# A change to a kernel

A Trainium2 kernel in raw Bass. Each change is traced through the code before it is run; then its result is given, and at the end why.

## The inputs

From the reference program:

~~~python
D_MODEL = 1024
BATCH = 1
SEQ = 128
DEPTH = 2
DEC_BATCH = 1
DEC_SEQ = 256
PAST_LEN = 128
GRID_W = 64
N_EVEN = (DEPTH + 1) // 2
N_ODD = DEPTH // 2
EPS = 1e-6
GLA_HEADS = 4
GLA_DK = D_MODEL // 16
GLA_DV = D_MODEL // 8
GLA_RANK = 16
GLA_CHUNK = 64
GLA_GATE_TAU = 16.0
GMLP_GROUPS = 4
GMLP_DIM = D_MODEL // 8
GMLP_CHUNK = 128
ATT_HEADS = 8
ATT_KV_HEADS = 2
HEAD_DIM = D_MODEL // ATT_HEADS
Q_BLOCK = 128
ROPE_THETA = 10000.0
MOE_GROUPS = 4
MOE_PER_GROUP = 8
N_EXPERTS = MOE_GROUPS * MOE_PER_GROUP
MOE_TOPK = 2
D_EXPERT = D_MODEL // 4
GLA_QK_W = GLA_HEADS * GLA_DK
GLA_V_W = GLA_HEADS * GLA_DV
GMLP_W = GMLP_GROUPS * GMLP_DIM
EVEN_SPLITS = (GLA_QK_W, 2 * GLA_QK_W, 2 * GLA_QK_W + GLA_V_W, 2 * GLA_QK_W + 2 * GLA_V_W,
               2 * GLA_QK_W + 2 * GLA_V_W + GLA_RANK, 2 * GLA_QK_W + 2 * GLA_V_W + 2 * GLA_RANK,
               2 * GLA_QK_W + 2 * GLA_V_W + 2 * GLA_RANK + GMLP_W)
EVEN_MIX = GLA_V_W + GMLP_W
ATT_Q_W = ATT_HEADS * HEAD_DIM
~~~

The reference program's inputs, by name, type and shape:

~~~text
x_prompt: float32 [1, 128, 1024]
x_sample: float32 [1, 256, 1024]
state_gla: float32 [1, 1, 2, 4, 64, 128]
cache_k: float32 [1, 1, 128, 2, 128]
cache_v: float32 [1, 1, 128, 2, 128]
c: float32 [1, 1024]
c_ctx: float32 [1024]
w_mod: float32 [2, 1024, 6144]
b_mod: float32 [2, 6144]
norm1_g: float32 [2, 1024]
norm2_g: float32 [2, 1024]
w_in_even: float32 [1, 1024, 2592]
w_gate_up: float32 [1, 2, 16, 256]
b_gate_up: float32 [1, 2, 256]
gla_norm_g: float32 [1, 128]
w_spatial: float32 [1, 4, 128, 128]
b_spatial: float32 [1, 4, 128]
w_out_even: float32 [1, 1024, 1024]
w_in_odd: float32 [1, 1024, 1536]
q_norm_g: float32 [1, 128]
k_norm_g: float32 [1, 128]
w_out_odd: float32 [1, 1024, 1024]
w_router_group: float32 [2, 1024, 4]
b_router_group: float32 [2, 4]
w_router_expert: float32 [2, 1024, 32]
b_router_expert: float32 [2, 32]
w_exp_gate: float32 [2, 32, 1024, 256]
w_exp_up: float32 [2, 32, 1024, 256]
w_exp_down: float32 [2, 32, 256, 1024]
final_norm_g: float32 [1024]
~~~

## The kernel

This version passes the check below. Parts that the changes do not touch are left out, as marked.

~~~python
from contextlib import ExitStack
import numpy as np
import concourse.bass as bass
from concourse import mybir
P = 128
D = 1024
KC = D // P
NB = 3
T = NB * P
EPS = 1e-6
COLS = 512
RING = 6
# ... lines 13 to 17 left out
ATT_HEADS, KV_HEADS, HD = 8, 2, 128
N_EXP, PER_GROUP, MOE_GROUPS = 32, 8, 4
F_EXP = D // 4
PAIRS = N_EXP // 2
HALF = 64
MAX_ROUNDS = T // HALF
GRID_W = 64
# ... lines 25 to 27 left out
AX = mybir.AxisListType
# ... lines 29 to 33 left out
def shape_constants():
# ... lines 35 to 39 left out
        masks[:, n, :] = same & other
    pick = np.zeros((P, 2 + 2 * 32), np.float32)
    for j in range(4):
# ... lines 43 to 49 stand in the diff
    row = (t // GRID_W).astype(np.float32)[:, None] * inv
    col = (t % GRID_W).astype(np.float32)[:, None] * inv
    ang = np.concatenate([row, col], axis=-1)
    rope = np.stack([np.cos(ang), np.sin(ang)], axis=1).astype(np.float32)
    rope = np.ascontiguousarray(rope.reshape(2, P, 2, HD // 2).transpose(1, 0, 2, 3))
    return {
        "k_ident": np.eye(P, dtype=np.float32),
        "k_before": (i[:, None] < i[None, :]).astype(np.float32),
        "k_iota": np.broadcast_to(i.astype(np.float32), (P, P)).copy(),
        "k_masks": masks,
        "k_pick": pick,
# ... lines 61 to 72 stand in the diff
    for step in EVEN_PLAN:
        if step == "part":
            first.append(("mod", i))
# ... lines 76 to 84 stand in the diff
ROOTS = ["norm_0", "ln", "gla", "norm_1", "norm_2", "qk", "norm_3", "norm_4"]
TURNS = [0, "cat", 1, 2, 3]
EVEN_COLS = [0, 2 * QK_W, 2 * QK_W + V_W, 2 * QK_W + 2 * V_W + 2 * GLA_RANK + 512, 2 * QK_W + 2 * V_W + 2 * GLA_RANK]
A_COL = 2 * QK_W + 2 * V_W
def slot_of(j):
    return (j - len(FIRST)) % RING
def scaled(i):
    return MODS[i][1] // 2 in (1, 4)
def fills_of(j):
    return sum(slot_of(i) == slot_of(j) for i in range(j + 1))
def last_in(slot, upto):
    return max(j for j in range(upto) if slot_of(j) == slot)
def build(nc, d, outs):
    ctx = ExitStack()
    sems = {}
    def S(name):
        if name not in sems:
            sems[name] = ctx.enter_context(nc.semaphore(name))
        return sems[name]
    address = {}
    def sb(name, cols, dt=F32, parts=P):
        address[name] = (nc.sbuf_base + 31) // 32 * 32
        return ctx.enter_context(nc.sbuf_tensor(name, [parts, cols], dt))
    with ctx:
        ring = sb("ring", RING * 4096)
        x_t = sb("x", NB * D)
        h_t = sb("h", NB * D)
        ht_t = sb("ht", KC * T)
        gs_t = sb("shift_scale", 4 * D)
        gt_t = sb("gate_rows", 2 * D)
        ar = sb("arena", 11264)
        ident = sb("ident", P)
        before = sb("before", P)
        iota = sb("iota", P)
# ... lines 119 to 125 stand in the diff
        mod_rows = nc.dram_tensor("mod_rows", (2, 6, 2, D), F32, kind="Internal").ap()
        X = x_t[:, :].rearrange("p (b n) -> p b n", b=NB)
        H = h_t[:, :].rearrange("p (b n) -> p b n", b=NB)
        HT = ht_t[:, :].rearrange("p (k t) -> p k t", k=KC)
        GS = gs_t[:, :].rearrange("p (a s n) -> p a s n", a=2, s=2)
        GT = gt_t[:, :].rearrange("p (s n) -> p s n", s=2)
        RC = ring[:, :].rearrange("p (r k n) -> p r k n", r=RING, k=KC)
        RG = ring[:, :].rearrange("p (r e k n) -> p r e k n", r=RING, e=2, k=KC)
        RD = ring[:, :].rearrange("p (r e k n) -> p r e k n", r=RING, e=2, k=2)
        RS = ring[:, :].rearrange("p (r e n) -> p r e n", r=RING, e=2)
        def bank(b):
            return psum[:, b, :]
# ... lines 138 to 140 left out
        class View:
            def __init__(self, base):
                self.at, self.base = 0, base
            def __call__(self, cols, pattern=None, parts=P, **sizes):
# ... lines 145 to 154 left out
        att_max, att_sum = sm(24, "p (i h) -> p i h", i=6), sm(24, "p (i h) -> p i h", i=6)
        q_ms, q_rs, q_rt = sm(30), sm(30), sm(30)
        cond_silu = cond_t[:, :].rearrange("p (k m) -> p k m", m=32)
        vm = View(ar)
        mod_part = [vm(COLS) for _ in range(2)]
        front_row = [vm(COLS, parts=2) for _ in range(FRONT)]
# ... lines 161 to 164 left out
        ATT = ve(12 * P, "p (i t) -> p i t", i=12)
        V = ve(NB * 512, "p (b n) -> p b n", b=NB)
        SG = ve(NB * 512, "p (b n) -> p b n", b=NB)
# ... lines 168 to 173 stand in the diff
        EX = [H[:, :, :].rearrange("p b n -> p (b n)")[:, i * 1536:(i + 1) * 1536].rearrange("p (c t) -> p c t", c=4) for i in range(2)]
        MASKS_F32 = SG.rearrange("p b n -> p (b n)")[:, 0:len(LEVELS) * P]
        vz = View(gs_t)
        Z = vz(4 * T, "p (c t) -> p c t", c=4)
        EZ = vz(4 * T, "p (c t) -> p c t", c=4)
        AT = vz(T, parts=32)
        WGU = vz(512, parts=32)
# ... lines 181 to 184 left out
        vs = View(gt_t)
# ... lines 186 to 194 left out
        KT = vo(KV_HEADS * 4 * P, "p (g b t) -> p g b t", g=KV_HEADS, b=4)
# ... lines 196 to 204 left out
        QT = H[:, :, :].rearrange("p b n -> p (b n)").rearrange("p (h t) -> p h t", h=8)
        vg_ = View(gs_t)
        PR = [PR0.rearrange("p (h n) -> p h n", h=4), vg_(1536, "p (h n) -> p h n", h=4)]
        PT = vg_(1536, "p (k n) -> p k n", k=3)
        OT = HT
        vx = View(ar)
        XT = vx(KC * P, "p (k s) -> p k s", k=KC)
# ... lines 212 to 218 left out
        HTS = [vx(256, "p (k s) -> p k s", k=2) for _ in range(2)]
        WR = vx(KC * 36, "p (k n) -> p k n", k=KC)
        BR = vx(8)[0:36, 0:1]
        PW = [vx(NB * P, "p (b s) -> p b s", b=NB) for _ in range(2)]
        PP = [rounded(f"places_{v}", "arena", vx.at + v * NB * P, NB * P).rearrange("p (b s) -> p b s", b=NB) for v in range(2)]
# ... lines 224 to 247 left out
        H_LO = rounded("h_low", "h", 0, NB * D).rearrange("p (b n) -> p b n", b=NB)
# ... lines 249 to 264 left out
        def rest_buffers(i):
            slot = slot_of(CHUNKS.index(("mod", i)))
            return RC[:, slot, 0, :], RC[0:2, slot, 1, :]
# ... lines 268 to 270 left out
        def used_up(eng, j):
            name, n = CHUNKS[j]
            if name == "mod" and n < FRONT:
                eng.wait_ge(S("mod_part_ps"), n + 1)
            elif name == "mod":
                eng.wait_ge(S("rest_stored"), 16 * (n - FRONT + 1))
            elif name == "even_in":
                eng.wait_ge(S(("qk_ps", "v_ps", "g_ps", "vg_ps", "u_ps")[n]), (4, 3, 3, 3, 3)[n])
            elif name == "even_out":
                eng.wait_ge(S("even_out_ps"), NB * (n + 1))
            elif name == "odd_in":
                eng.wait_ge(S("odd_in_ps"), NB * ((2, 0, 1).index(n) + 1))
            else:
                eng.wait_ge(S("odd_out_ps"), NB * (n + 1))
        block = ctx.enter_context(nc.Block())
        @block.sync
        def _(sp):
            def load_chunk(j):
                sp.dma_start(RC[:, slot_of(j)], col_src(j)).then_inc(S(f"chunk_in_{slot_of(j)}"), 16)
            def load_experts(l, a, first_expert, slot):
                w = d[("w_exp_gate", "w_exp_up", "w_exp_down")[a]][l].rearrange("e (p k) n -> p e (k n)", p=P)
                sp.dma_start(RS[:, slot], w[:, bass.ds(first_expert, 2), :]).then_inc(S(f"moe{l}_in_{slot}"), 16)
            with nc.allow_non_contiguous_dma(reason="small vectors by channel"):
# ... lines 294 to 302 stand in the diff
                    sp.dma_start(X[:, 1:3, :], d["x_sample"][0].rearrange("(b p) n -> p b n", p=P)).then_inc(S("x_loaded"), 16)
                if j >= RING:
                    used_up(sp, j - RING)
                load_chunk(j)
            def experts(l, before_first):
                for u in range(2):
                    for a in range(3):
                        before_first(3 * u + a)
                        load_experts(l, a, 2 * u, 3 * u + a)
                R = rounds_of(sp, l)
                with sp.Fori(1, R * (PAIRS // 2)) as i:
                    for u in range(2):
                        first_expert = sp.snap(((i * 2 + u) % PAIRS) * 2)
                        multiplied = sp.snap(i * 2 + (u - 1))
                        down_multiplied = sp.snap(i * 4 + (2 * u - 2))
                        sp.wait_ge(S(f"moe{l}_gate_up"), multiplied)
                        sp.sem_inc(S("slots_freed"), 1)
                        load_experts(l, 0, first_expert, 3 * u)
                        load_experts(l, 1, first_expert, 3 * u + 1)
                        sp.wait_ge(S(f"moe{l}_down"), down_multiplied)
                        sp.sem_inc(S("slots_freed"), 1)
                        load_experts(l, 2, first_expert, 3 * u + 2)
# ... lines 325 to 343 stand in the diff
                pool.dma_start(dst, src).then_inc(S(sem), 16)
            def load_rows(u, part, dst, sem):
                n = dst.shape[1]
                l = u // 2
                src = mod_rows[l, 3 * (u % 2) + part[0]:3 * (u % 2) + part[1]].rearrange("a s n -> (a s n)")
                pool.dma_start(dst, src.rearrange("(o n) -> o n", o=1).broadcast_to([P, n])).then_inc(S(sem), 16)
# ... lines 350 to 361 left out
                load(b_spat, d["b_spatial"][0].rearrange("g t -> t g"))
            def store_mod(i, row, sem):
# ... lines 364 to 372 stand in the diff
            pool.memset(S1.rearrange("p a h v -> p (a h v)"), 0.0).then_inc(S("pool_zeros"), 1)
            pool.wait_ge(S("pool_zeros"), 2)
            for a in range(2):
# ... lines 376 to 391 stand in the diff
                    dst = outs["new_state_gla"][0, 0, a, hh::2].rearrange("c d v -> d c v")
                    pool.dma_start(dst, ST_OUT[64 * hh:64 * hh + 64, a]).then_inc(S("stored"), 16)
            pool.wait_ge(S("gla_out"), 3)
            load_rows(0, (2, 3), gt_t[:, :], "gate_in")
            load_router(0)
            pool.wait_ge(S("gla_gain_ready"), 1)
            load_rows(1, (0, 2), gs_t[:, :], "rows_in")
            def experts(l):
                u = 2 * l + 1
                pool.wait_ge(S("x_updated"), NB * u)
                load_rows(u, (2, 3), gt_t[:, :], "gate_in")
                pool.wait_ge(S("turned"), 6 * (TURNS.index(u) + 1))
                pool.wait_ge(S("h_top"), l + 1)
                pool.tensor_tensor(H_LO, H, H_HI, ALU.subtract).then_inc(S("h_split"), 1)
                R = rounds_of(pool, l)
                pool.wait_ge(S(f"moe{l}_xs_ps"), R * (PAIRS * 2) + 2)
                pool.sem_inc(S("rows_free"), 1)
# ... lines 409 to 420 stand in the diff
            pool.wait_ge(S("probs_t_used"), 6)
            load_rows(3, (0, 2), gs_t[:, :], "rows_in")
            load_router(1)
            pool.wait_ge(S("stored"), 16 * 6)
            experts(1)
# ... lines 426 to 432 left out
        def _(pe):
            def chunk(name, n):
                j = CHUNKS.index((name, n))
# ... lines 436 to 443 left out
            def project(to, b, w):
                for k in range(KC):
                    mm = pe.matmul(bank(to), HT[:, k, b * P:(b + 1) * P], w[:, k, :], start=(k == 0), stop=(k == KC - 1))
# ... lines 447 to 487 stand in the diff
                if i >= 1:
                    mod_sum(i - 1)
                if 2 <= i < 6:
                    spread(i - 2)
            mod_sum(FRONT - 1)
# ... lines 493 to 495 left out
            t.then_inc(S("sides_turned"), 1)
            pe.wait_ge(S("front_row_ready"), FRONT)
# ... lines 498 to 501 left out
            for c in range(4):
                for k in range(KC):
                    mm = pe.matmul(psum[:, c, 0:T], w[:, k, c * P:(c + 1) * P], HT[:, k, :], start=(k == 0), stop=(k == KC - 1))
                mm.then_inc(S("qk_ps"), 1)
            for k in range(KC):
                mm = pe.matmul(psum[0:32, 4, 0:T], WA[:, k, :], HT[:, k, :], start=(k == 0), stop=(k == KC - 1))
            mm.then_inc(S("decay_in_ps"), 1)
# ... lines 509 to 518 left out
            def scores(n):
# ... lines 520 to 525 left out
                for r in range(2):
                    rows = slice(64 * r, 64 * r + 64)
                    for i in range(6):
                        b, c = divmod(i, 2)
                        mm = pe.matmul(psum[:, 2 * r + i // 4, (i % 4) * P:(i % 4 + 1) * P], src[rows, 2 + c, b * P:(b + 1) * P],
                                       src[rows, c, b * P:(b + 1) * P], start=True, stop=True)
                mm.then_inc(S("scores_ps"), 1)
            mod = FRONT
            for step in EVEN_PLAN:
                if step == "part":
                    mod_products(mod)
                    continue
                if step == "sum":
                    mod_sum(mod)
                    mod += 1
                    continue
                if isinstance(step, int):
                    scores(step)
                    continue
                name, b = step[:-1], int(step[-1])
                before_it = {"g": "v", "vg": "g", "u": "vg"}[name]
                if b == 0:
                    w = chunk("even_in", {"g": 2, "vg": 3, "u": 4}[name])
# ... lines 549 to 555 stand in the diff
                    t = pe.transpose(psum[:, 4 + a, jc * P:(jc + 1) * P], E2[:, 2 + a, jc % 2, (jc // 2) * P:(jc // 2 + 1) * P], ident[:, :])
            t.then_inc(S("sides_turned"), 1)
            pe.wait_ge(S("kdt_ready"), 1)
            for a in range(2):
                for j in range(2):
                    blk = j if a == 0 else 2 * j
                    for h in range(GLA_HEADS):
                        c, r = divmod(h, 2)
                        mm = pe.matmul(psum[64 * r:64 * r + 64, 6 + a, (2 * j + c) * P:(2 * j + c + 1) * P],
                                       KDT[:, 4 * a + 2 * j + c, 64 * r:64 * r + 64], V[:, blk, h * P:(h + 1) * P], start=True, stop=True)
            mm.then_inc(S("state_ps"), 1)
            pe.wait_ge(S("att_merged"), 16)
            pe.wait_ge(S("states_ready"), 2)
            for b in range(NB):
                for h in range(GLA_HEADS):
                    c, r = divmod(h, 2)
                    to = psum[:, b, h * P:(h + 1) * P]
                    mm = pe.matmul(to, ATT[:, 6 * r + 2 * b + c, :], V[:, b, h * P:(h + 1) * P], start=True, stop=(b == 0))
                    if b > 0:
# ... lines 575 to 577 left out
                        mm = pe.matmul(to, E2[:, 1, c, (b - 1) * P:b * P], bwd, start=False, stop=True)
                mm.then_inc(S("gla_out"), 1)
# ... lines 580 to 589 left out
            def experts(l):
# ... lines 591 to 597 left out
                for k in range(KC):
                    mm = pe.matmul(psum[0:36, 6, 0:T], WR[:, k, :], HT[:, k, :], start=(k == 0), stop=(k == KC - 1))
                mm.then_inc(S("logits_ps"), 1)
# ... lines 601 to 609 left out
                for a in range(NB):
                    mm = pe.matmul(psum[:, 6, 96:128], ones[:, :], oh_sum[:, a, :], start=(a == 0), stop=(a == NB - 1))
                mm.then_inc(S("counts_ps"), 1)
                def gather(q, v, first=False):
# ... lines 614 to 616 left out
                    for half in range(2):
                        cols = slice(half * 512, (half + 1) * 512)
                        for b in range(NB):
                            pe.matmul(bank(half), PP[v][:, b, :], H_HI[:, b, cols], start=(b == 0), stop=False)
                            mm = pe.matmul(bank(half), PP[v][:, b, :], H_LO[:, b, cols], start=False, stop=(b == NB - 1))
                        mm.then_inc(M("xs_ps"), 1)
# ... lines 623 to 634 left out
                def combine(q, first=False):
                    pe.wait_ge(M("y_split"), q * 2 + 2)
                    pe.wait_ge(M("slots_t"), q + 1)
                    for c in range(6):
                        b, n = divmod(c, 2)
                        to = bank((6, 7, 4, 5, 6, 7)[c])
# ... lines 641 to 644 left out
                        pe.matmul(to, PPT[:, b, :], Y_LO[:, cols], start=False, stop=True).then_inc(M("back_ps"), 1)
                def pair(q, v, first=False):
# ... lines 647 to 651 left out
                    for k in range(KC):
                        for e in range(2):
                            mm = pe.matmul(psum[64 * e:64 * e + 64, 2, :], XT[:, k, 64 * e:64 * e + 64], RG[:, 3 * v:3 * v + 2, e, k, :],
                                           start=(k == 0), stop=(k == KC - 1))
                    mm.then_inc(M("gate_up"), 1)
# ... lines 657 to 669 left out
                    for n in range(2):
                        for k in range(2):
                            for e in range(2):
                                mm = pe.matmul(psum[64 * e:64 * e + 64, 4 + n, :], HTS[v][:, k, 64 * e:64 * e + 64],
                                               RD[:, 3 * v + 2, e, k, n * 512:(n + 1) * 512], start=(k == 0), stop=(k == 1))
                        mm.then_inc(M("down"), 1)
# ... lines 676 to 682 left out
                R = rounds_of(pe, l)
                with pe.Fori(1, R * (PAIRS // 2)) as i:
                    for v in range(2):
                        pair(i * 2 + v, v)
                combine(R * PAIRS - 1)
            experts(0)
# ... lines 689 to 691 left out
            for i, n in enumerate((2, 0, 1)):
                w = chunk("odd_in", n)
# ... lines 694 to 696 left out
                    project((6 + 3 * i + b) % 8, b, w).then_inc(S("odd_in_ps"), 1)
            pe.wait_ge(S("odd_small"), 16 * 5)
            pe.wait_ge(S("qkv_ready"), 9)
# ... lines 700 to 705 stand in the diff
                if b == 2:
                    pe.wait_ge(S("q_t_ready"), 2)
                    pe.wait_ge(S("k_t_ready"), 2)
# ... lines 709 to 716 left out
            def att_scores(i):
                b, g = divmod(i, 2)
                pe.wait_ge(S("exps_ready"), i)
                if i == 0:
                    pe.wait_ge(S("q_t_ready"), 6)
                    pe.wait_ge(S("k_t_ready"), 4)
                keys = KT[:, g, 0:1, :] if b == 0 else KT[:, g, 1:4, :]
                for hh in range(4):
                    mm = pe.matmul(psum[:, hh, 0:keys.shape[1] * P], QT[:, 4 * g + hh, b * P:(b + 1) * P], keys, start=True, stop=True)
                mm.then_inc(S("att_scores_ps"), 1)
            att_scores(0)
            for i in range(6):
# ... lines 729 to 742 left out
                for kb in range(blocks):
# ... lines 744 to 747 left out
                    mm = pe.matmul(bank(7), vals, PT[:, kb, :], start=(kb == 0), stop=(kb == blocks - 1))
                mm.then_inc(S("probs_t_used"), 1)
# ... lines 750 to 755 left out
        def att_out(act, i):
            b, g = divmod(i, 2)
            act.wait_ge(S("probs_t_used"), i + 1)
            act.copy(OT[:, 4 * g:4 * g + 4, b * P:(b + 1) * P], bank(7).rearrange("p (h t) -> p h t", h=4)).then_inc(S("att_out_ready"), 1)
        @block.scalar
        def _(act):
# ... lines 762 to 764 left out
            def norm_squares(u):
                if u == 0:
                    act.wait_ge(S("x_loaded"), 32)
                for b in range(NB):
                    if u > 0:
                        act.wait_ge(S("x_updated"), NB * (u - 1) + b + 1)
                    a = act.activation(H[:, b, :], X[:, b, :], ACT.Square, accum_out=ss[:, b:b + 1])
                a.then_inc(S("squares"), 1)
            def inverse_root(tag, v, y):
                n = ROOTS.index(tag) + 1
                act.wait_ge(S("mean_squares"), n)
                act.activation(y, v, ACT.Ln).then_inc(S("root_log"), 1)
                act.wait_ge(S("root_log"), n)
                act.activation(y, y, ACT.Exp, scale=-0.5).then_inc(S("root_guess"), 1)
            def ht_copies(u):
                for b in range(NB):
                    act.wait_ge(S("turned"), 6 * TURNS.index(u) + 2 * b + 1)
                    act.copy(HT[:, 0:4, b * P:(b + 1) * P], bank(2 * b).rearrange("p (k t) -> p k t", k=4)).then_inc(S("ht_ready"), 1)
            act.wait_ge(S("cond_in"), 32)
            act.wait_ge(S("cond_zero"), 1)
            act.activation(cond_silu[:, :, 0:2], cond, ACT.Silu).then_inc(S("cond_ready"), 1)
            for i in range(FRONT):
                act.wait_ge(S("mod_part_ps"), i + 1)
                if i >= 2:
                    act.wait_ge(S("mod_sum_ps"), i - 1)
                act.copy(mod_part[i % 2], bank(i % 2)).then_inc(S("mod_part_sb"), 1)
                if 2 <= i < 6:
                    part, half = divmod(i - 2, 2)
                    for s in range(2):
                        act.wait_ge(S("spread_ps"), 2 * (i - 2) + s + 1)
                        act.copy(GS[:, part, s, half * COLS:(half + 1) * COLS], bank(6 + s)).then_inc(S("spread_sb"), 1)
                if i == 6:
                    norm_squares(0)
                if i == 8:
                    inverse_root("norm_0", ms, rs)
            ht_copies(0)
            act.wait_ge(S("front_stored"), 16 * (FRONT - 4))
# ... lines 802 to 805 left out
            act.copy(AT, psum[0:32, 4, 0:T]).then_inc(S("decay_in_ready"), 1)
            def evacuate(name, dst, b):
                act.wait_ge(S(f"{name}_ps"), b + 1)
                act.copy(dst[:, b, :], bank(5 + b)).then_inc(S(f"{name}_ready"), 1)
# ... lines 810 to 812 left out
            act.wait_ge(S("z_logs"), 1)
            act.activation(EZ, EZ, ACT.Ln, bias=1.0).then_inc(S("z_logs"), 1)
# ... lines 815 to 832 stand in the diff
                    else:
                        evacuate(step[:-1], {"g": SG, "vg": VG, "u": U}[step[:-1]], int(step[-1]))
                return mod
            before_levels = EVEN_PLAN.index(0)
            mod = in_plan(EVEN_PLAN[:before_levels], FRONT)
# ... lines 838 to 843 left out
            in_plan(EVEN_PLAN[before_levels:], mod)
            act.wait_ge(S("sides_turned"), 2)
            act.copy(KDT.rearrange("p i t -> p (i t)"), psum[:, 4:6, :].rearrange("p b n -> p (b n)")).then_inc(S("kdt_ready"), 1)
# ... lines 847 to 849 left out
            act.activation(U, U, ACT.Gelu_apprx_tanh).then_inc(S("activated"), 1)
# ... lines 851 to 853 left out
            act.copy(O.rearrange("p b n -> p (b n)"), psum[:, 0:3, :].rearrange("p b n -> p (b n)")).then_inc(S("o_ready"), 1)
# ... lines 855 to 857 left out
            def experts(l):
# ... lines 859 to 869 left out
                def rows_copies(q, first=False):
                    for half in range(2):
# ... lines 872 to 874 left out
                        act.copy(XS[:, half * 512:(half + 1) * 512], bank(half)).then_inc(M("xs_sb"), 1)
                def x_copies(q, first=False):
                    for half in range(2):
# ... lines 878 to 880 left out
                        act.copy(XT[:, 4 * half:4 * half + 4, :], bank(half).rearrange("p (k s) -> p k s", k=4)).then_inc(M("x_sb"), 1)
# ... lines 882 to 886 left out
                def pair(q, v, first=False, second=False):
# ... lines 888 to 895 left out
                    for n in range(2):
# ... lines 897 to 899 left out
                        act.activation(Y[:, n * 512:(n + 1) * 512], bank(4 + n), ACT.Copy, scale=w_slot).then_inc(M("y_sb"), 1)
# ... lines 901 to 903 left out
                pair(1, 1, second=True)
                R = rounds_of(act, l)
                with act.Fori(1, R * (PAIRS // 2)) as i:
                    for v in range(2):
                        pair(i * 2 + v, v)
            experts(0)
            norm(2)
            ht_copies(2)
            for i in range(9):
                c, b = divmod(i, 3)
# ... lines 914 to 920 stand in the diff
                    act.copy(QT[:, 4 * half:4 * half + 4, b * P:(b + 1) * P],
                             bank(3 * (b % 2) + half).rearrange("p (h t) -> p h t", h=4)).then_inc(S("q_t_ready"), 1)
            for i in range(6):
                n = P if i < 2 else 3 * P
                act.wait_ge(S("max_ready"), i + 1)
                if i >= 2:
                    act.wait_ge(S("probs_turned"), i - 1)
                for hh in range(4):
                    a = act.activation(PR[i % 2][:, hh, 0:n], psum[:, hh, 0:n], ACT.Exp, bias=att_max[:, i, hh:hh + 1],
                                       scale=HD ** -0.5, accum_out=att_sum[:, i, hh:hh + 1])
# ... lines 931 to 934 left out
            experts(1)
            norm(4)
        @block.vector
        def _(dve):
            links = [0]
            def link(ins):
                links[0] += 1
                ins.then_inc(S("dve_links"), 1)
                dve.wait_ge(S("dve_links"), links[0])
            def inverse_root(tag, v, y, t):
                dve.wait_ge(S("root_guess"), ROOTS.index(tag) + 1)
                link(dve.tensor_tensor(t, y, y, ALU.mult))
                link(dve.tensor_tensor(t, t, v, ALU.mult))
                link(dve.tensor_scalar(t, t, -0.5, 1.5, ALU.mult, ALU.add))
                link(dve.tensor_tensor(y, y, t, ALU.mult))
# ... lines 950 to 952 left out
            def norm_means(u):
                dve.wait_ge(S("squares"), u + 1)
                if u > 0:
                    dve.wait_ge(S("x_updated"), NB * u)
                dve.tensor_scalar(ms, ss, 1.0 / D, EPS, ALU.mult, ALU.add).then_inc(S("mean_squares"), 1)
            def norm_apply(u):
# ... lines 959 to 963 left out
                for b in range(NB):
                    s = min(b, 1)
                    gain = GS[:, 1, s, :] if u < 4 else GS[:, 0, 0, :]
# ... lines 967 to 972 left out
            def ht_copies(u):
                for b in range(NB):
                    dve.wait_ge(S("turned"), 6 * TURNS.index(u) + 2 * b + 2)
                    dve.tensor_copy(HT[:, 4:8, b * P:(b + 1) * P], bank(2 * b + 1).rearrange("p (k t) -> p k t", k=4)).then_inc(S("ht_ready"), 1)
            def update(u, ps, bank_of, buf):
                dve.wait_ge(S("gate_in"), 16 * (u + 1))
                for c in range(6):
# ... lines 980 to 982 left out
                    link(dve.tensor_tensor(buf[c % 2], bank(bank_of(c)), GT[:, min(b, 1), cols], ALU.mult))
                    a = dve.tensor_tensor(X[:, b, cols], X[:, b, cols], buf[c % 2], ALU.add)
                    if n == 1:
# ... lines 986 to 991 stand in the diff
                dve.wait_ge(S("mod_sum_ps"), i + 1)
                sums = psum[0:2, 2 + i % 2, :]
                if scaled(i):
                    link(dve.tensor_copy(front_row[i], psum[0:2, 4 + i % 2, :]))
                    a = dve.scalar_tensor_tensor(front_row[i], sums, 1.0, front_row[i], ALU.add, ALU.mult)
                else:
                    a = dve.tensor_copy(front_row[i], sums)
                a.then_inc(S("front_row_ready"), 1)
            dve.wait_ge(S("masks_in"), 16)
            dve.tensor_copy(masks[:, :], MASKS_F32).then_inc(S("masks_ready"), 1)
            dve.wait_ge(S("sides_turned"), 1)
            dve.tensor_copy(WST.rearrange("p g t -> p (g t)"), bank(7)).then_inc(S("spatial_ready"), 1)
            norm_apply(0)
            ht_copies(0)
            dve.wait_ge(S("front_stored"), 16 * (FRONT - 4))
# ... lines 1007 to 1027 left out
            dve.tensor_tensor(to_b, blocks(BB)[:, :, 0:3:2, 0:1].broadcast_to([P, 2, 2, P]), blocks(BB)[:, :, 0:3:2, :], ALU.subtract).then_inc(S("sums_ready"), 1)
            def level_decays(n):
# ... lines 1030 to 1041 left out
                dve.tensor_tensor(ex[:, 2:4, :, 1, :], border_b, g[:, :, :, 1, :], ALU.subtract).then_inc(S("decays_ready"), 1)
# ... lines 1043 to 1123 left out
            def experts(l):
# ... lines 1125 to 1150 left out
                dve.tensor_tensor(top_f[:, :, 1:2], top_v[:, :, 1:2], top_v[:, :, 0:1], ALU.subtract).then_inc(S("router_sub"), 1)
# ... lines 1152 to 1208 left out
                def add_back(q, first=False):
                    for c in range(6):
# ... lines 1211 to 1215 left out
                        dve.tensor_tensor(acc, acc, bank((6, 7, 4, 5, 6, 7)[c]), ALU.add).then_inc(M("added"), 1)
                def split(q):
# ... lines 1218 to 1222 left out
                    dve.tensor_tensor(Y_LO, Y, Y_HI, ALU.subtract).then_inc(M("y_split"), 1)
                def pair(q, v, first=False, second=False):
                    places(q + 1, 1 - v, second=first)
                    hidden(q, v, first, second)
                    if not first:
                        add_back(q - 1, second)
# ... lines 1229 to 1231 left out
                pair(1, 1, second=True)
                R = rounds_of(dve, l)
                with dve.Fori(1, R * (PAIRS // 2)) as i:
                    for v in range(2):
                        pair(i * 2 + v, v)
                add_back(R * PAIRS - 1)
                dve.wait_ge(M("added"), R * (PAIRS * 6))
                dve.wait_ge(M("x_sb"), R * (PAIRS * 2) + 2)
                dve.wait_ge(S("gate_in"), 16 * (u + 1))
                for b in range(NB):
                    link(dve.tensor_tensor(UPD_M[b % 2], ACC[:, b, :], GT[:, min(b, 1), :], ALU.mult))
                    dve.tensor_tensor(X[:, b, :], X[:, b, :], UPD_M[b % 2], ALU.add).then_inc(S("x_updated"), 1)
            experts(0)
            norm(2)
# ... lines 1246 to 1251 stand in the diff
                link(dve.tensor_tensor(sq, heads, heads, ALU.mult))
                link(dve.tensor_reduce(q_ms[:, 10 * b:10 * b + 10], sq, AX.X, ALU.add))
            dve.tensor_scalar(q_ms, q_ms, 1.0 / HD, EPS, ALU.mult, ALU.add).then_inc(S("mean_squares"), 1)
            inverse_root("qk", q_ms, q_rs, q_rt)
            for b in range(NB):
                heads = QKV[:, b, 0:1280].rearrange("p (h n) -> p h n", h=10)
                inv = q_rs[:, 10 * b:10 * b + 10].rearrange("p (h o) -> p h o", o=1).broadcast_to([P, 10, HD])
                link(dve.tensor_tensor(heads, heads, inv, ALU.mult))
                dve.tensor_tensor(heads[:, 0:8, :], heads[:, 0:8, :], GQ.rearrange("p (o n) -> p o n", o=1).broadcast_to([P, 8, HD]), ALU.mult)
                a = dve.tensor_tensor(heads[:, 8:10, :], heads[:, 8:10, :], GK.rearrange("p (o n) -> p o n", o=1).broadcast_to([P, 2, HD]), ALU.mult)
# ... lines 1262 to 1265 left out
                x1, x2 = heads[:, :, 0:HD:2], heads[:, :, 1:HD:2]
# ... lines 1267 to 1269 left out
                dve.tensor_tensor(RT3, x1, sin, ALU.mult)
                link(dve.tensor_tensor(RT4, x2, cos, ALU.mult))
                dve.tensor_tensor(x1, RT1, RT2, ALU.subtract)
# ... lines 1273 to 1295 stand in the diff
                dve.tensor_copy(PT[:, 0:blocks_, :], psum[:, 4:4 + blocks_, :]).then_inc(S("probs_t_ready"), 1)
            update(2, "odd_out_ps", lambda c: c, UPD_O)
            experts(1)
            norm(4)
_INS = ["x_prompt", "x_sample", "state_gla", "cache_k", "cache_v", "c", "c_ctx", "w_mod", "b_mod", "norm1_g", "norm2_g",
# ... lines 1301 to 1316 left out
~~~

## The check

Each version is built for the chip and then run in the instruction-level simulator with its race detector on. The run must end, and the outputs must be finite and agree with the reference within bounds. A version can fail by a data race, a semaphore race, a deadlock, NaN or inf, wrong values, a read of memory that it has not written, or a refusal by the build. The simulator fills memory that was never written with NaN and refuses most reads of bytes that still belong to an earlier tile. The race detector takes semaphore waits and drains, with what follows from them, as order. Queue order serves between TensorE's matmuls and transposes, except in the row-tile case below; on another engine it does not order a compute instruction's write after an earlier compute instruction's read, whatever the distance. It also counts as data races, when nothing orders them, two engines on one PSUM bank and 32-partition quadrant, reads included; two matmuls from different row tiles of one tiling mode into one bank and quadrant; and two Pool instructions in which different Q7 cores both read or both write the same 16 partitions, the cores being counted from each operand's start partition. A wait on an engine's compute instruction covers its earlier compute instructions. Most reads of SBUF or PSUM bytes last written under another tensor's name are refused, padding included.

## Change 1, to the kernel above

~~~diff
--- before.py
+++ after.py
@@ -43,7 +43,7 @@
         for s in range(2):
             pick[32 * j + s, s] = 1.0
     for r in range(32):
-        pick[r, 2 + 2 * r:4 + 2 * r] = 1.0
+        pick[[r, 32 + r], 2 + 2 * r:4 + 2 * r] = 1.0
     n_freq = HD // 4
     t = np.arange(2 * P)
     inv = (10000.0 ** (-np.arange(n_freq, dtype=np.float32) / n_freq)).astype(np.float32)
@@ -61,12 +61,13 @@
         "k_rope": rope,
     }
 MOD_FRONT = [(0, 0), (0, 1), (0, 2), (0, 3), (0, 8), (0, 9), (1, 2), (1, 3), (1, 8), (1, 9)]
-MOD_REST = [(0, 4), (0, 5), (0, 6), (0, 7), (0, 10), (0, 11), (1, 0), (1, 1), (1, 4), (1, 5), (1, 6), (1, 7), (1, 10), (1, 11)]
+MOD_EVEN = [(0, 4), (0, 5), (0, 6), (0, 7), (0, 10), (0, 11), (1, 0), (1, 1)]
+MOD_ODD = [(1, 4), (1, 5), (1, 6), (1, 7), (1, 10), (1, 11)]
+MOD_REST = MOD_EVEN + MOD_ODD
 MODS = MOD_FRONT + MOD_REST
 FRONT = len(MOD_FRONT)
-EVEN_PLAN = ["part", "g0", "sum", "part", "g1", "sum", 0, "part", "g2", "sum", "part", 1, "sum", "part", "vg0", "sum", "part", 2, "sum",
-             "part", "vg1", "sum", "part", 3, "sum", "part", "vg2", "sum", "part", 4, "sum", "part", "u0", "sum", "part", 5, "sum",
-             "part", "u1", "sum", 6, "part", "u2", "sum", 7]
+EVEN_PLAN = ["part", "g0", "sum", "part", "g1", "sum", 0, "part", "g2", "sum", 1, "part", "vg0", "sum", 2, "part", "vg1", "sum", 3,
+             "part", "vg2", "sum", 4, "part", "u0", "sum", 5, "part", "u1", "sum", 6, "u2", 7]
 def weight_chunks():
     first = [("mod", i) for i in range(FRONT)] + [("even_in", 0), ("even_in", 1)]
     i = FRONT
@@ -76,9 +77,9 @@
             i += 1
         elif step in ("g0", "vg0", "u0"):
             first.append(("even_in", {"g0": 2, "vg0": 3, "u0": 4}[step]))
-    assert i == len(MODS)
+    assert i == FRONT + len(MOD_EVEN)
     first += [("even_out", n) for n in range(2)]
-    second = [("odd_in", n) for n in (2, 0, 1)] + [("odd_out", n) for n in range(2)]
+    second = [("odd_in", n) for n in (2, 0, 1)] + [("mod", m) for m in range(i, len(MODS))] + [("odd_out", n) for n in range(2)]
     return first, second
 FIRST, SECOND = weight_chunks()
 CHUNKS = FIRST + SECOND
@@ -119,7 +120,8 @@
         masks = sb("masks", len(LEVELS) * P, U8)
         ones = sb("ones", P)
         pick = sb("pick", 2 + 2 * 32)
-        mod_bias = sb("mod_bias", COLS, parts=32)
+        mod_bias = sb("mod_bias", COLS, F32R, parts=64)
+        pick_bias = sb("pick_bias", 2 * 32, F32R, parts=64)
         cond_t = sb("cond_silu", KC * 32)
         small = sb("small", 264)
         psum = ctx.enter_context(nc.psum_tensor("psum", [P, 8, 512], F32))
@@ -168,6 +170,7 @@
         VG = ve(NB * 512, "p (b n) -> p b n", b=NB)
         U = ve(NB * 512, "p (b n) -> p b n", b=NB)
         WST = ve(GROUPS * P, "p (g t) -> p g t", g=GROUPS)
+        bias_raw = U[0:64, 1, :]
         cond = WST.rearrange("p g t -> p (g t)")[:, 0:KC * 2].rearrange("p (k s) -> p k s", s=2)
         WA = VG[:, 0:1, 0:256].rearrange("p o (k n) -> p (o k) n", k=KC)
         WS_RAW = U[:, 0, :].rearrange("p (g s) -> p g s", g=GROUPS)
@@ -294,9 +297,11 @@
                 sp.dma_start(cond[:, :, 0:1].rearrange("p k s -> p (k s)"), d["c_ctx"].rearrange("(p k) -> p k", k=KC)).then_inc(S("cond_in"), 16)
                 sp.dma_start(cond[:, :, 1:2].rearrange("p k s -> p (k s)"), d["c"][0].rearrange("(p k) -> p k", k=KC)).then_inc(S("cond_in"), 16)
             sp.dma_start(pick[:, :], d["k_pick"]).then_inc(S("mod_small"), 16)
-            sp.dma_start(mod_bias[0:24, :], d["b_mod"].rearrange("l (n c) -> (l n) c", c=COLS)).then_inc(S("mod_small"), 16)
-            for part in range(2):
-                sp.dma_start(mod_bias[24 + 4 * part:28 + 4 * part, :], d[("norm1_g", "norm2_g")[part]].rearrange("l (h c) -> (l h) c", c=COLS)).then_inc(S("mod_small"), 16)
+            for r in (0, 32):
+                sp.dma_start(bias_raw[r:r + 24, :], d["b_mod"].rearrange("l (n c) -> (l n) c", c=COLS)).then_inc(S("mod_small"), 16)
+                for part in range(2):
+                    gains = d[("norm1_g", "norm2_g")[part]].rearrange("l (h c) -> (l h) c", c=COLS)
+                    sp.dma_start(bias_raw[r + 24 + 4 * part:r + 28 + 4 * part, :], gains).then_inc(S("mod_small"), 16)
             for j in range(len(FIRST)):
                 if j == 3:
                     sp.dma_start(X[:, 0, :], d["x_prompt"][0]).then_inc(S("x_loaded"), 16)
@@ -325,19 +330,19 @@
                 return R
             R = experts(0, lambda slot: used_up(sp, last_in(slot, len(FIRST))))
             sp.wait_ge(S("moe0_gate_up"), R * PAIRS - 1)
-            load_chunk(len(FIRST))
-            load_chunk(len(FIRST) + 1)
+            for j in range(2):
+                load_chunk(len(FIRST) + j)
             sp.wait_ge(S("moe0_down"), R * (2 * PAIRS) - 2)
             load_chunk(len(FIRST) + 2)
             sp.wait_ge(S("moe0_gate_up"), R * PAIRS)
-            load_chunk(len(FIRST) + 3)
-            load_chunk(len(FIRST) + 4)
-            def before_first(slot):
-                if slot < len(SECOND):
-                    used_up(sp, len(FIRST) + slot)
-                else:
-                    sp.wait_ge(S("moe0_down"), R * (2 * PAIRS))
-            experts(1, before_first)
+            for j in range(3, 5):
+                load_chunk(len(FIRST) + j)
+            sp.wait_ge(S("moe0_down"), R * (2 * PAIRS))
+            load_chunk(len(FIRST) + 5)
+            for j in range(RING, len(SECOND)):
+                used_up(sp, len(FIRST) + j - RING)
+                load_chunk(len(FIRST) + j)
+            experts(1, lambda slot: used_up(sp, last_in(slot, len(CHUNKS))))
         @block.gpsimd
         def _(pool):
             def load(dst, src, sem="consts"):
@@ -364,9 +369,6 @@
                 l, n = MODS[i]
                 part, half = divmod(n, 2)
                 pool.dma_start(mod_rows[l, part, :, half * COLS:(half + 1) * COLS], row).then_inc(S(sem), 16)
-            for i in range(4, FRONT):
-                pool.wait_ge(S("front_row_ready"), i + 1)
-                store_mod(i, front_row[i], "front_stored")
             load(WA, d["w_in_even"][0].rearrange("(p k) n -> p k n", k=KC)[:, :, A_COL:A_COL + 2 * GLA_RANK], "even_small")
             load(WS_RAW, d["w_spatial"][0].rearrange("g t s -> t g s"), "even_small")
             pool.memset(S0.rearrange("p a h v -> p (a h v)"), 0.0).then_inc(S("pool_zeros"), 1)
@@ -376,16 +378,21 @@
                 for h in range(GLA_HEADS):
                     r = 64 * (h % 2)
                     load(S0[r:r + 64, a, h, :], d["state_gla"][0, 0, a, h], "state_in")
+            for i in range(4, FRONT):
+                pool.wait_ge(S("front_row_ready"), i + 1)
+                store_mod(i, front_row[i], "front_stored")
             pool.wait_ge(S("h_ready"), NB)
             pool.memset(WGU, 0.0).then_inc(S("pool_zeros"), 1)
             pool.wait_ge(S("pool_zeros"), 3)
             for a in range(2):
                 load(WGU[a * GLA_RANK:(a + 1) * GLA_RANK, a * QK_W:(a + 1) * QK_W], d["w_gate_up"][0, a], "even_small")
             load(GLAG, d["gla_norm_g"][0].rearrange("(o n) -> o n", o=1).broadcast_to([P, P]), "even_small")
-            for i in range(FRONT, len(MODS)):
-                pool.wait_ge(S("rest_row_ready"), i - FRONT + 1)
-                store_mod(i, rest_buffers(i)[1], "rest_stored")
-                pool.wait_ge(S("rest_stored"), 16 * (i - FRONT + 1))
+            def store_rest(mods):
+                for i in mods:
+                    pool.wait_ge(S("rest_row_ready"), i - FRONT + 1)
+                    store_mod(i, rest_buffers(i)[1], "rest_stored")
+                    pool.wait_ge(S("rest_stored"), 16 * (i - FRONT + 1))
+            store_rest(range(FRONT, FRONT + len(MOD_EVEN)))
             pool.wait_ge(S("states_ready"), 1)
             for a in range(2):
                 for hh in range(2):
@@ -409,12 +416,13 @@
             experts(0)
             load_rows(2, (0, 2), gs_t[:, :], "rows_in")
             pool.wait_ge(S("x_updated"), NB * 2)
-            load_rows(2, (2, 3), gt_t[:, :], "gate_in")
             load(CK, d["cache_k"][0, 0].rearrange("t g n -> t (g n)"), "odd_small")
             load(CV, d["cache_v"][0, 0].rearrange("t g n -> t (g n)"), "odd_small")
             load(ROPE, d["k_rope"], "odd_small")
             load(GQ, d["q_norm_g"][0].rearrange("(o n) -> o n", o=1).broadcast_to([P, P]), "odd_small")
             load(GK, d["k_norm_g"][0].rearrange("(o n) -> o n", o=1).broadcast_to([P, P]), "odd_small")
+            store_rest(range(FRONT + len(MOD_EVEN), len(MODS)))
+            load_rows(2, (2, 3), gt_t[:, :], "gate_in")
             pool.wait_ge(S("qk_normed"), 1)
             pool.dma_start(outs["new_cache_k"][0, 0].rearrange("t g n -> t (g n)"), QKV[:, 0, 1024:1280]).then_inc(S("stored"), 16)
             pool.dma_start(outs["new_cache_v"][0, 0].rearrange("t g n -> t (g n)"), QKV[:, 0, 1280:1536]).then_inc(S("stored"), 16)
@@ -447,41 +455,47 @@
                 return mm
             def mod_products(i):
                 w = chunk("mod", i)
-                row = 12 * MODS[i][0] + MODS[i][1]
                 if i < FRONT:
                     to = i % 2
                     if i >= 2:
                         pe.wait_ge(S("mod_part_sb"), i - 1)
-                else:
+                elif i < FRONT + len(MOD_EVEN):
                     to = 4
                     if i > FRONT:
                         pe.wait_ge(S("rest_row_ready"), i - FRONT)
+                else:
+                    to = 6
+                    pe.wait_ge(S("mod_part_sb"), i)
                 for r in range(2):
                     for j in range(4):
                         k = 4 * r + j
-                        pe.matmul(psum[32 * j:32 * j + 32, to, :], cond_silu[:, k, :], w[:, k, :], start=(r == 0), stop=(r == 1 and j > 0))
-                pe.matmul(psum[0:2, to, :], pick[0:32, 2 + 2 * row:4 + 2 * row], mod_bias[:, :], start=False, stop=True).then_inc(S("mod_part_ps"), 1)
+                        mm = pe.matmul(psum[32 * j:32 * j + 32, to, :], cond_silu[:, k, :], w[:, k, :], start=(r == 0), stop=(r == 1))
+                mm.then_inc(S("mod_part_ps"), 1)
             def mod_sum(i):
+                l, n = MODS[i]
+                row = 12 * l + n
+                gain = 24 + 4 * (n // 6) + 2 * l + n % 2
                 pe.wait_ge(S("mod_part_sb"), i + 1)
-                if i >= FRONT:
-                    pe.matmul(psum[0:2, 4, :], pick[:, 0:2], rest_buffers(i)[0], start=True, stop=True).then_inc(S("mod_sum_ps"), 1)
-                    return
-                if i >= 2:
-                    pe.wait_ge(S("front_row_ready"), i - 1)
-                mm = pe.matmul(psum[0:2, 2 + i % 2, :], pick[:, 0:2], mod_part[i % 2], start=True, stop=True)
-                if scaled(i):
-                    l, n = MODS[i]
-                    row = 24 + 4 * (n // 6) + 2 * l + n % 2
-                    mm = pe.matmul(psum[0:2, 4 + i % 2, :], pick[0:32, 2 + 2 * row:4 + 2 * row], mod_bias[:, :], start=True, stop=True)
-                mm.then_inc(S("mod_sum_ps"), 1)
+                if i < FRONT:
+                    to, part = 2 + i % 2, mod_part[i % 2]
+                    if i >= 2:
+                        pe.wait_ge(S("front_row_ready"), i - 1)
+                    if scaled(i):
+                        pe.matmul(psum[0:2, 4 + i % 2, :], pick_bias[:, 2 * gain:2 * gain + 2], mod_bias[:, :], start=True, stop=True)
+                else:
+                    to, part = 4 if i < FRONT + len(MOD_EVEN) else 7, rest_buffers(i)[0]
+                    if i >= FRONT + len(MOD_EVEN):
+                        pe.wait_ge(S("rest_row_ready"), i - FRONT)
+                pe.matmul(psum[0:2, to, :], pick[:, 0:2], part, start=True, stop=False)
+                pe.matmul(psum[0:2, to, :], pick_bias[:, 2 * row:2 * row + 2], mod_bias[:, :], start=False, stop=True).then_inc(S("mod_sum_ps"), 1)
             def spread(i):
                 pe.wait_ge(S("front_row_ready"), i + 1)
+                pe.wait_ge(S("consts"), 16 * 5)
                 for s in range(2):
                     if i >= 1:
                         pe.wait_ge(S("spread_sb"), 2 * (i - 1) + s + 1)
                     pe.matmul(bank(6 + s), ident[0:2, s:s + 1].broadcast_to([2, P]), front_row[i], start=True, stop=True).then_inc(S("spread_ps"), 1)
-            pe.wait_ge(S("mod_small"), 16 * 4)
-            pe.wait_ge(S("consts"), 16 * 5)
+            pe.wait_ge(S("bias_ready"), 2)
             pe.wait_ge(S("cond_ready"), 1)
             for i in range(FRONT):
                 mod_products(i)
@@ -549,7 +563,7 @@
                 pe.wait_ge(S(f"{before_it}_ready"), b + 1)
                 project(5 + b, b, w).then_inc(S(f"{name}_ps"), 1)
             pe.wait_ge(S("u_ready"), 3)
-            pe.wait_ge(S("rest_row_ready"), len(MOD_REST))
+            pe.wait_ge(S("rest_row_ready"), len(MOD_EVEN))
             pe.wait_ge(S("to_end_ready"), 1)
             for a in range(2):
                 for jc in range(4):
@@ -700,6 +714,10 @@
             for g in range(KV_HEADS):
                 t = pe.transpose(psum[:, 7, g * P:(g + 1) * P], CK[:, g * P:(g + 1) * P], ident[:, :])
             t.then_inc(S("sides_turned"), 1)
+            pe.wait_ge(S("k_t_ready"), 1)
+            for i in range(FRONT + len(MOD_EVEN), len(MODS)):
+                mod_products(i)
+                mod_sum(i)
             for b in range(NB):
                 pe.wait_ge(S("qk_normed"), b + 1)
                 base = 3 * (b % 2)
@@ -815,18 +833,21 @@
             evacuate("v", V, 1)
             evacuate("v", V, 2)
             act.wait_ge(S("masks_ready"), 1)
+            def mod_copies(i, part_bank, sum_bank, which=("part", "sum")):
+                if "part" in which:
+                    act.wait_ge(S("mod_part_ps"), i + 1)
+                    act.copy(rest_buffers(i)[0], bank(part_bank)).then_inc(S("mod_part_sb"), 1)
+                if "sum" in which:
+                    act.wait_ge(S("mod_sum_ps"), i + 1)
+                    act.copy(rest_buffers(i)[1], psum[0:2, sum_bank, :]).then_inc(S("rest_row_ready"), 1)
             def level_exp(n):
                 act.wait_ge(S("decays_ready"), n)
                 act.activation(EX[(n - 1) % 2], EX[(n - 1) % 2], ACT.Exp, scale=1.0 / GLA_TAU).then_inc(S("decays_exp"), 1)
             def in_plan(steps, mod):
                 for step in steps:
-                    if step == "part":
-                        act.wait_ge(S("mod_part_ps"), mod + 1)
-                        act.copy(rest_buffers(mod)[0], bank(4)).then_inc(S("mod_part_sb"), 1)
-                    elif step == "sum":
-                        act.wait_ge(S("mod_sum_ps"), mod + 1)
-                        act.copy(rest_buffers(mod)[1], psum[0:2, 4, :]).then_inc(S("rest_row_ready"), 1)
-                        mod += 1
+                    if step in ("part", "sum"):
+                        mod_copies(mod, 4, 4, step)
+                        mod += step == "sum"
                     elif isinstance(step, int):
                         if step < 7:
                             level_exp(step + 1)
@@ -914,7 +935,10 @@
                 n = (2, 0, 1)[c]
                 act.wait_ge(S("odd_in_ps"), i + 1)
                 act.copy(QKV[:, b, n * 512:(n + 1) * 512], bank((6 + i) % 8)).then_inc(S("qkv_ready"), 1)
-            inverse_root("qk", q_ms, q_rs)
+            for i in range(FRONT + len(MOD_EVEN), len(MODS)):
+                if i == len(MODS) - 4:
+                    inverse_root("qk", q_ms, q_rs)
+                mod_copies(i, 6, 7)
             for b in range(NB):
                 for half in range(2):
                     act.wait_ge(S("q_turned"), 2 * b + half + 1)
@@ -986,6 +1010,11 @@
                         a.then_inc(S("x_updated"), 1)
             dve.memset(ones[:, :], 1.0)
             dve.memset(cond_silu, 0.0).then_inc(S("cond_zero"), 1)
+            dve.wait_ge(S("mod_small"), 16 * 7)
+            dve.tensor_copy(pick_bias[:, :], pick[0:64, 2:2 + 2 * 32])
+            dve.tensor_copy(mod_bias[:, :], bias_raw).then_inc(S("bias_ready"), 1)
+            dve.wait_ge(S("bias_ready"), 1)
+            dve.tensor_tensor(mod_bias[32:64, :], bias_raw[32:64, :], mod_bias[32:64, :], ALU.subtract).then_inc(S("bias_ready"), 1)
             for i in range(FRONT):
                 if i == 7:
                     norm_means(0)
@@ -1246,6 +1275,8 @@
             ht_copies(2)
             dve.wait_ge(S("qkv_ready"), 9)
             dve.wait_ge(S("odd_small"), 16 * 5)
+            dve.wait_ge(S("sides_turned"), 3)
+            dve.tensor_copy(KT[:, :, 1, :], psum[:, 7, 0:256].rearrange("p (g t) -> p g t", g=2)).then_inc(S("k_t_ready"), 1)
             sq = SQ_QK
             for b in range(NB):
                 heads = QKV[:, b, 0:1280].rearrange("p (h n) -> p h n", h=10)
@@ -1273,23 +1304,25 @@
                 dve.tensor_tensor(x2, RT3, RT4, ALU.add).then_inc(S("qk_normed"), 1)
                 if b == 1:
                     dve.wait_ge(S("qk_normed"), 2)
-            dve.wait_ge(S("sides_turned"), 3)
-            dve.tensor_copy(KT[:, :, 1, :], psum[:, 7, 0:256].rearrange("p (g t) -> p g t", g=2)).then_inc(S("k_t_ready"), 1)
             for b in range(NB):
                 dve.wait_ge(S("k_turned"), b + 1)
                 dst = KT[:, :, 0 if b == 0 else b + 1, :]
                 dve.tensor_copy(dst, psum[:, 3 * (b % 2) + 2, 0:256].rearrange("p (g t) -> p g t", g=2)).then_inc(S("k_t_ready"), 1)
+            def score_max(i):
+                dve.wait_ge(S("att_scores_ps"), i + 1)
+                link(dve.tensor_reduce(att_max[:, i, :], psum[:, 0:4, 0:P if i < 2 else 3 * P], AX.X, ALU.max))
+                dve.tensor_scalar(att_max[:, i, :], att_max[:, i, :], -HD ** -0.5, None, ALU.mult).then_inc(S("max_ready"), 1)
+            score_max(0)
             for i in range(6):
                 n = P if i < 2 else 3 * P
                 blocks_ = n // P
-                dve.wait_ge(S("att_scores_ps"), i + 1)
-                link(dve.tensor_reduce(att_max[:, i, :], psum[:, 0:4, 0:n], AX.X, ALU.max))
-                dve.tensor_scalar(att_max[:, i, :], att_max[:, i, :], -HD ** -0.5, None, ALU.mult).then_inc(S("max_ready"), 1)
                 dve.wait_ge(S("exps_ready"), i + 1)
                 link(dve.reciprocal(att_sum[:, i, :], att_sum[:, i, :]))
                 pr = PR[i % 2][:, :, 0:n]
                 inv = att_sum[:, i, :].rearrange("p (h o) -> p h o", o=1).broadcast_to([P, 4, n])
                 dve.tensor_tensor(pr, pr, inv, ALU.mult).then_inc(S("probs_ready"), 1)
+                if i < 5:
+                    score_max(i + 1)
                 dve.wait_ge(S("probs_turned"), i + 1)
                 if i >= 1:
                     dve.wait_ge(S("probs_t_used"), i)
~~~

### Trace

1. Hunks in order.
   - `pick` gains ones in rows 32+r.
   - MOD_REST splits into MOD_EVEN (8) and MOD_ODD (6). EVEN_PLAN is rewritten. The odd mods join SECOND after the three `odd_in`.
   - `mod_bias` becomes F32R with 64 parts. `pick_bias` is new. `bias_raw` is U[0:64, 1, :].
   - SP issues seven `mod_small` DMAs, and its ring refills around experts(0) change.
   - Pool's front stores move behind the state loads. `store_rest` is split, and the `gate_in` load for u=2 moves behind the odd stores.
   - PE moves the bias from the product to the sum. Odd mods use banks 6 and 7, and the `consts` wait moves into `spread`. A `k_t_ready` wait is added.
   - ACT gets `mod_copies`, with the qk root in the middle of the odd mods.
   - DVE builds the bias in high and low parts, copies the cache keys earlier, and takes score maxima one step ahead.

2. Bias data. For r=0, rows 0..23, 24..27 and 28..31 arrive. For r=32, rows 32..55, 56..59 and 60..63 arrive. All 64 rows are written. The DMA count is 1 + 2·3 = 7, which matches `wait_ge(S("mod_small"), 16 * 7)`. DVE copies all rows to F32R (bias_ready 1), waits for 1, then writes rows 32..63 as raw minus rounded (2). Both SBUF inputs start at partition 32, so they share a quadrant. `pick_bias` is copied from pick[0:64, 2:66] before that, and PE's `bias_ready` 2 covers it and, through DVE's wait, `pick` itself. With ones in rows r and 32+r, the sum is high plus low, close to the fp32 bias.

3. Do `bias_raw` bytes collide with mod_part or front_row? The vm buffers take 2·512 + 10·512 = 6144 columns. From ATT on, the ve buffers take 5·1536 + 512 = 8192 of the 11264. The start of ve is left out. WS_RAW is U row 0, cond is WST and WA is VG, all disjoint from U row 1. ACT's later write to U row 1 follows `u_ps`, and PE reaches that only after `bias_ready` 2. Nothing printed overlaps.

4. Space. Bytes per partition: ring 98304; x, h and ht 36864; gs 16384; gt 8192; arena 45056; ident, before and iota 1536; masks 1024 if there are eight levels; ones 512; pick 288 padded; mod_bias 2048; pick_bias 256; cond 1024; small 1056. The sum is 212544 against 212992, the 208 KiB the Trainium skill's SBUF page leaves. That leaves a few hundred bytes. The initial `sbuf_base` is not printed, so this stays a small risk. The growth is 256 bytes.

5. PE front. `mod_products` ends with j=3, r=1 and increments there. Each of the four column quadrants has its own start and stop, so all 128 rows of the bank are written. In `mod_sum` the fp32 matmul has start=True and the F32R matmul has start=False on the same [0:2] rows and columns. By the PSUM page the bits are set, so the second adds. The gain matmul goes to bank 4+i%2 after `front_row_ready` i-1, which frees it. One matmul has K=128 and the other K=64 at row 0, so they are not two row tiles of one mode. Both operands of the new matmul are F32R.

6. `spread` reads ident after `consts` 80, and first runs at i=2. `pick`, the product and the sum need no constants from Pool. That closes the moved wait.

7. Even plan. The "part" steps precede g0, g1, g2, vg0, vg1, vg2, u0 and u1: eight, with eight sums, so the assertion gives 18. FIRST has 10+2+8+3+2 = 25 chunks. j=12 is mod 10, 13 g, 14 mod 11, 15 mod 12, 16 mod 13, 17 vg, 18 mod 14, 19 mod 15, 20 mod 16, 21 u, 22 mod 17. j=19 waits for `g_ps` 3, and g2 comes before mod 15's part. j=21 waits for mod 12 stored, j=23 for `vg_ps` 3. None depends on its own chunk. PE and ACT read the same plan, and ACT's level_exp(n+1) at step n still precedes scores(n+1). In bank 4, part i waits for `rest_row_ready` i-10, and sum i waits for `mod_part_sb` i+1.

8. Pool's moved front stores. The state loads wait only for Pool's own zeros. S0 and S1 total 2048 columns, the size of gt_t, though their base view is not printed. The stores still come before the `h_ready` wait, so the `front_stored` waits on ACT and DVE are met.

9. SP second half. SECOND is odd_in ×3, mods 18..23, odd_out ×2 = 11 chunks. Slots 0 and 1 refill after gate_up R·16-1, slot 2 after down R·32-2, slots 3 and 4 after the last gate_up, slot 5 after the last down. Then j=6, 7, 8 wait for `odd_in_ps` 3, 6, 9, and j=9, 10 for mods 18 and 19 stored. The last fills before experts(1) are 31, 32, 33, 34, 35, 30 for slots 0..5, and `used_up` covers each.

10. Odd mods by hand. At i=18 PE waits for `mod_part_sb` 18, which is 10+8 and already met. Bank 6's last qkv read is covered by `qkv_ready` 9. Bank 7 held the CK transposes, and DVE's copy is closed by `k_t_ready` 1. At i=19 bank 6 waits for part 18's copy, and bank 7 for `rest_row_ready` 9. At i=23 the values are 23 and 13. ACT's copies then come before its q_t copies, and `q_t_ready` 6 gates the scores, so banks 6 and 7 are free for attention.

11. Cycle at the qk root? ACT does mods 18 and 19, then waits for DVE's mean squares. DVE needs `qkv_ready` 9, `odd_small` 80 and `sides_turned` 3, all before PE's mod loop. Pool issues the odd_small loads before `store_rest`. SP's load of mod 21 depends on `odd_in_ps` alone. There is no cycle.

12. Are mod_rows read too early? Rows (2, (0,2)) need (1,0)..(1,3), from the front and MOD_EVEN. The gate (1,4),(1,5) is now read after Pool waited for all stores. Unit 3 needs (1,6)..(1,11), which are also stored. `update(2)` still waits for `gate_in` 48.

13. The KT copy moved earlier. Its count stays first among four, and CK is complete. Whether SQ_QK or the rotary temporaries share KT's bytes lies in left-out lines 196 to 204. The verdict does not rest on it.

14. Maxima ahead. DVE does mult(i), score_max(i+1), then PT copy(i). It needs `att_scores_ps` i+2, and PE's att_scores(i+1) asks for `exps_ready` i+1, already met. The call's place is in left-out lines. If it stands before the PV products of step i there is no cycle. ACT's exp(i+1) writes the other PR buffer, after `probs_turned` i. For i=5 no maximum is asked for.

15. Weighing: no certain fault appears in the printed lines. The riskiest new access is PE's use of banks 6 and 7 for the odd mods, closed by `pe.wait_ge(S("k_t_ready"), 1)` together with the `mod_part_sb` and `rest_row_ready` waits. What remains is the tight space, a hidden overlap with KT, and the hidden place of att_scores. The forecast is that the version passes.

Verdict before the run: it passes the check (chance of passing: 80 in 100).

### Result

The version passed the check.

## Why change 1 passed

A near version failed with a data race:

~~~text
RaceCondition: Single-core race (core 0)
READ(arena) without proper synchronization with prior op WRITE(arena) that updates odd_small to 48, but this READ only waited on odd_small >= 0. The prior op is SDMA packets on SWDGE queue 0 (qPoolDynamic) engines 0,1,2,3,4,5,6,7,8,9,10,11,12,13,14,15 (#47 on engine 0).
Prior Instruction I-396 :  PL DMACopy out=[dt.float32@arena_set+6144:[[11264, 128], [1, 256]]] in=[dt.float32@in_k_rope_set:[[256, 128], [1, 256]]] queue=qPoolDynamic mode=Copy oob_is_err=True cce_op=AluOpType.bypass single_packet=False ant_dge_precooked=False  update:S[odd_small]+=16
[cut]
~~~

From that version to this one:

~~~diff
--- before.py
+++ after.py
@@ -416,4 +416,5 @@
             experts(0)
             load_rows(2, (0, 2), gs_t[:, :], "rows_in")
+            pool.wait_ge(S("x_updated"), NB * 2)
             load(CK, d["cache_k"][0, 0].rearrange("t g n -> t (g n)"), "odd_small")
             load(CV, d["cache_v"][0, 0].rearrange("t g n -> t (g n)"), "odd_small")
@@ -422,5 +423,4 @@
             load(GK, d["k_norm_g"][0].rearrange("(o n) -> o n", o=1).broadcast_to([P, P]), "odd_small")
             store_rest(range(FRONT + len(MOD_EVEN), len(MODS)))
-            pool.wait_ge(S("x_updated"), NB * 2)
             load_rows(2, (2, 3), gt_t[:, :], "gate_in")
             pool.wait_ge(S("qk_normed"), 1)
~~~

Hunk 10 reshapes Pool's queue after `experts(0)`. The `gate_in` load used to follow `pool.wait_ge(S("x_updated"), NB * 2)` and now comes after the odd stores, so the wait can look as if it belongs to the gate load alone. It also guards `load(CK, ...)` to `load(GK, ...)`, which write into `arena`, the tensor that the first expert stage also uses through its view `vx`. The count 6 is three from `update(0)` and three from the tail of DVE's `experts(0)`.

The near version put that wait behind the five loads and `store_rest`. Its run reports a `READ(arena)` that "only waited on odd_small >= 0" against I-396, the `in_k_rope_set` copy into `arena_set+6144`; "to 48" fits the third load, ROPE. The reader is cut off; it is likely an instruction of the first expert stage. Pool's last printed wait in `experts(0)` is for `moe0_xs_ps`, the last gather, and `load_rows(2, (0, 2), ...)` adds none, so nothing printed orders the loads after the expert work that follows that gather.

With the wait first, the loads start only after DVE's last addition into X. The rule that an unordered read and write of the same bytes fail comes from the check and the message. The gate load loses nothing: it still follows the wait, and `store_rest` puts the new (1, 4) and (1, 5) rows in DRAM first.

On a chip. No chip run of this version is shown, and a pass in the simulator leaves that open.

The trace in hindsight. The forecast was right. The closest were step 11, which orders the loads before `store_rest`, and step 12, which orders the gate rows; neither asks when the odd loads may overwrite the arena, the place where the near version broke, so the pass was reached without closing that risk. Step 3 (the base of `ve`), step 8 (the base of S0 and S1), step 13 (SQ_QK and the rotary temporaries against KT) and step 14 (the place of `att_scores`) rested on left-out lines. Step 4 adds up again to 212544, with a few hundred bytes left, if there are eight levels. The result settles these doubts for the build and the simulator: the space fits, no overlap with KT is reported, and no cycle appears at the attention maxima.

To carry over. When a DMA load is moved past a wait on a queue, check every load that remains behind the wait: in a reused arena the wait may guard those loads too, so list the earlier readers and writers of their bytes.
